# A change to a kernel

A Trainium2 kernel in Tile. Each change is traced through the code before it is run; then its result is given, and at the end why.

## The inputs

From the reference program:

~~~python
D_MODEL = 1024
BATCH = 1
SEQ = 512
DEPTH = 2
N_MIXERS = 2
N_ATTN_LAYERS = (DEPTH + 1) // 2
N_MLSTM_LAYERS = DEPTH // 2
DIL_CONFIGS = ((128, 1), (512, 4), (2048, 16))
N_GROUPS = len(DIL_CONFIGS)
ATTN_HEADS = 8
ATTN_HEAD_DIM = 128
ATTN_WIDTH = ATTN_HEADS * ATTN_HEAD_DIM
ATTN_IN_WIDTH = N_GROUPS * 3 * ATTN_WIDTH
ROT_DIM = ATTN_HEAD_DIM // 4
ROPE_THETA = 500000.0
BLOCK = 128
MLSTM_HEADS = 8
MLSTM_QK_DIM = D_MODEL // 2 // MLSTM_HEADS
MLSTM_V_DIM = D_MODEL // MLSTM_HEADS
QK_WIDTH = MLSTM_HEADS * MLSTM_QK_DIM
MLSTM_IN_WIDTH = 2 * QK_WIDTH + 2 * D_MODEL + 2 * MLSTM_HEADS
MLSTM_CHUNK = 64
CONV_WIDTH = 4
D_FF = -(-8 * D_MODEL // (3 * 256)) * 256
RMS_EPS = 1e-6
kernel_name = 'hybrid_dilated_attn_mlstm'
_drawn_inputs = setup_inputs
def setup_inputs(seed: int = 0) -> dict:
    key = jax.random.key(seed)
    ks = jax.random.split(key, 20)
    def dense(k, shape, fan_in):
        return jax.random.normal(k, shape, jnp.float32) * (fan_in ** -0.5)
    def gain(k, shape):
        return 1.0 + 0.05 * jax.random.normal(k, shape, jnp.float32)
    x = jax.random.normal(ks[0], (BATCH, SEQ, D_MODEL), jnp.float32)
    offset = jax.random.randint(ks[1], (BATCH, 1), 0, 4096, dtype=jnp.int32)
    positions = offset + jnp.arange(SEQ, dtype=jnp.int32)[None, :]
    return {
        'x': x,
        'positions': positions,
        'attn_norm': gain(ks[2], (N_ATTN_LAYERS, D_MODEL)),
        'attn_w_in': dense(ks[3], (N_ATTN_LAYERS, D_MODEL, ATTN_IN_WIDTH), D_MODEL),
        'attn_w_out': dense(ks[4], (N_ATTN_LAYERS, ATTN_WIDTH, D_MODEL), ATTN_WIDTH),
        'mlstm_norm': gain(ks[5], (N_MLSTM_LAYERS, D_MODEL)),
        'mlstm_w_in': dense(ks[6], (N_MLSTM_LAYERS, D_MODEL, MLSTM_IN_WIDTH), D_MODEL),
        'mlstm_conv_w': dense(ks[7], (N_MLSTM_LAYERS, CONV_WIDTH, 2 * QK_WIDTH), CONV_WIDTH),
        'mlstm_conv_b': 0.02 * jax.random.normal(ks[8], (N_MLSTM_LAYERS, 2 * QK_WIDTH), jnp.float32),
        'mlstm_ig_bias': 0.1 * jax.random.normal(ks[9], (N_MLSTM_LAYERS, MLSTM_HEADS), jnp.float32),
        'mlstm_fg_bias': 3.0 + 0.1 * jax.random.normal(ks[10], (N_MLSTM_LAYERS, MLSTM_HEADS), jnp.float32),
        'mlstm_head_gain': gain(ks[11], (N_MLSTM_LAYERS, D_MODEL)),
        'mlstm_w_out': dense(ks[12], (N_MLSTM_LAYERS, D_MODEL, D_MODEL), D_MODEL),
        'ffn_norm': gain(ks[13], (DEPTH, D_MODEL)),
        'ffn_w_in': dense(ks[14], (DEPTH, D_MODEL, 2 * D_FF), D_MODEL),
        'ffn_w_out': dense(ks[15], (DEPTH, D_FF, D_MODEL), D_FF),
        'final_norm': gain(ks[16], (D_MODEL,)),
    }
def setup_inputs(seed=0):
    import zlib
    import numpy as np
    out = dict(_drawn_inputs(seed))
    spreads = {}
    factors = {'attn_norm': 2.711,
     'mlstm_conv_b': 4.767,
     'mlstm_ig_bias': 200.0,
     'mlstm_fg_bias': 32.08,
     'mlstm_head_gain': 5.13}
    for name, (base, spread) in spreads.items():
        noise = np.random.default_rng([zlib.crc32(name.encode()), seed]).standard_normal(out[name].shape)
        drawn = base * np.exp(spread * noise) if base else spread * noise
        out[name] = jnp.asarray(drawn.astype(out[name].dtype))
    for name, factor in factors.items():
        out[name] = (out[name] * factor).astype(out[name].dtype)
    return out
~~~

## The kernel

This version passes the check below. Parts that the changes do not touch are left out, as marked.

~~~python
import itertools
import math
from contextlib import ExitStack
import numpy as np
import concourse.bass as bass
import concourse.tile as tile
from concourse import mybir
from concourse._compat import with_exitstack
F32 = mybir.dt.float32
F32R = mybir.dt.float32r
I32 = mybir.dt.int32
AF = mybir.ActivationFunctionType
ALU = mybir.AluOpType
AX = mybir.AxisListType
P = 128
SEQ = 512
D = 1024
KC = D // P
TB = SEQ // P
HEADS = 8
D_FF = 2816
FC = D_FF // P
EPS = 1e-6
NEG = -1e30
QK_SCALE = 128.0 ** -0.5
TWO_PI = 2.0 * math.pi
ROUND = 1.5 * 2.0 ** 23
# ... lines 28 to 30 left out
PT_BUFS = 4
W_BUFS = 3
SPLITS = [(0, 0), (0, 1), (1, 0)]
K_ID, K_MA, K_M2, K_GA, K_GB, K_MC, K_MB, K_INV, K_SGN, K_END = (
    0, 128, 384, 512, 640, 768, 772, 776, 777, 778)
def shape_constants():
# ... lines 37 to 49 left out
    c[:, K_INV] = np.tile(inv, 8)
    c[:, K_SGN] = np.where(np.arange(P) % 32 < 16, -1.0, 1.0)
    return c
@with_exitstack
def tile_hybrid_dilated_attn_mlstm(
# ... lines 55 to 57 left out
):
# ... lines 59 to 61 left out
    def pool(stack, name, **kw):
        return stack.enter_context(tc.tile_pool(name=name, bufs=1, **kw))
# ... lines 64 to 66 left out
    ps = pool(ctx, "psum", space=bass.MemoryType.PSUM)
    def tap(name, ap):
        if dbg is not None and name in dbg:
            nc.sync.dma_start(dbg[name], ap.bitcast(F32) if ap.dtype == F32R else ap)
    cst = cp.tile([P, K_END], F32, name="cst")
# ... lines 72 to 77 left out
    attn_rows = cp.tile([KC, P], F32, name="attn_rows")
    nc.scalar.dma_start(attn_rows, attn_norm.rearrange("a (r p) -> (a r) p", p=P))
    ones = cp.tile([P, P], F32, name="ones")
    nc.vector.memset(ones, 1.0)
    warm = cp.tile([P, 1], F32, name="warm")
    nc.scalar.activation(warm, ones[:, 0:1], AF.Sin)
    cols = cp.tile([P, 80], F32, name="cols")
    rows = cp.tile([80 - KC, P], F32, name="rows")
    row_of = {"attn": 0}
    def load_rows():
        r0 = KC
        nc.gpsimd.dma_start(cst[:, P:], consts[:, P:])
        for key, src in (
            ("mlstm", mlstm_norm[0:1]), ("ffn", ffn_norm), ("head", mlstm_head_gain[0:1]),
            ("convb", mlstm_conv_b[0:1]), ("convw", mlstm_conv_w[0]),
        ):
            flat = src.rearrange("a (r p) -> (a r) p", p=P)
            n = flat.shape[0]
            row_of[key] = r0
            nc.gpsimd.dma_start(rows[r0 - KC:r0 - KC + n, :], flat)
            r0 += n
    def transpose_rows():
        tp = ps.tile([P, 512], F32, tag="t", name="rowsT", bufs=1)
        nc.tensor.transpose(tp[:, :80 - KC], rows, ident[:80 - KC, :80 - KC])
        nc.vector.tensor_copy(cols[:, KC:], tp[:, :80 - KC])
    def col(key, i):
        return cols[:, row_of[key] + i:row_of[key] + i + 1]
    later = []
    tick = [0]
    order = itertools.count()
    def defer(n, fn):
        later.append((tick[0] + n, next(order), fn))
    def advance():
        tick[0] += 1
        run_deferred(lambda t: t <= tick[0])
    def run_deferred(due=lambda t: True):
        while True:
            ready = sorted((e for e in later if due(e[0])), key=lambda e: e[:2])
            if not ready:
                return
            later.remove(ready[0])
            ready[0][2]()
    def acc_tile(name):
        return ps.tile([P, 512], F32, tag="acc", name=name, bufs=3)
    def rsqrt_newton(tp_pool, v, n, name, y=None):
        if y is None:
            y = tp_pool.tile([P, n], F32, tag="rs_y%d" % n, name=name + "_y", bufs=2)
        a = tp_pool.tile([P, n], F32, tag="rs_a%d" % n, name=name + "_a", bufs=2)
        nc.vector.tensor_single_scalar(a.bitcast(I32), v.bitcast(I32), 1, op=ALU.arith_shift_right)
        nc.vector.tensor_scalar(y.bitcast(I32), a.bitcast(I32), -1, 0x5F3759DF, op0=ALU.mult, op1=ALU.add)
        for _ in range(3):
            nc.vector.scalar_tensor_tensor(a, y, -0.5, y, op0=ALU.mult, op1=ALU.mult)
            nc.vector.tensor_tensor(a, a, v, op=ALU.mult)
            nc.vector.scalar_tensor_tensor(y, a, 1.5, y, op0=ALU.add, op1=ALU.mult)
        return y
    def load_chunk(src, shape, name):
        n = int(np.prod(shape[1:]))
        view = lambda t: t[:, :n].rearrange("p (a b) -> p a b", a=shape[1])
        raw = wp.tile([P, 1024], F32, tag="wraw", name=name + "_w", bufs=W_BUFS)
        if isinstance(src, list):
            w = n // shape[1] // len(src)
            for i, s in enumerate(src):
                nc.sync.dma_start(view(raw)[:, :, i * w:(i + 1) * w], s)
        else:
            nc.sync.dma_start(view(raw), src)
        return raw, n, view, name
    def split_chunk(chunk):
        raw, n, view, name = chunk
        hi = wp.tile([P, 1024], F32R, tag="whi", name=name + "_h", bufs=W_BUFS)
        lo = wp.tile([P, 1024], F32R, tag="wlo", name=name + "_l", bufs=W_BUFS)
        nc.scalar.activation(hi[:, :n], raw[:, :n], AF.Copy)
        nc.vector.tensor_tensor(lo[:, :n], raw[:, :n], hi[:, :n].bitcast(F32), op=ALU.subtract)
        return view(hi), view(lo)
    def split_weights(src, shape, name):
        return split_chunk(load_chunk(src, shape, name))
    def weight_chunk(w2d, ch, c0, n, name):
        rows = slice(ch * 4 * P, (ch * 4 + n) * P)
        if isinstance(w2d, list):
            src = [w[rows, c:c + P].rearrange("(k p) n -> p k n", p=P) for w, c in w2d]
        else:
            src = w2d[rows, c0:c0 + 256].rearrange("(k p) n -> p k n", p=P)
        return load_chunk(src, [P, n, 256], name)
    def split_act(hi, lo, src, gain):
        if gain is None:
            nc.scalar.activation(hi, src, AF.Copy)
            nc.vector.tensor_tensor(lo, src, hi.bitcast(F32), op=ALU.subtract)
        else:
            nc.scalar.activation(hi, src, AF.Copy, scale=gain)
            nc.vector.scalar_tensor_tensor(lo, src, gain, hi.bitcast(F32), op0=ALU.mult, op1=ALU.subtract)
    def x_tiles(name):
        hi = [xp.tile([P, SEQ], F32R, tag="xh%d" % k, name="%s_h%d" % (name, k)) for k in range(KC)]
        lo = [xp.tile([P, SEQ], F32R, tag="xl%d" % k, name="%s_l%d" % (name, k)) for k in range(KC)]
        return hi, lo
    def project(pairs, w2d, c0, nk, evac, name, hook=None, ready=()):
        hi, lo = pairs
        acc = [acc_tile("%s_%d" % (name, m)) for m in range(2)]
        for ch in range((nk + 3) // 4):
            n = min(4, nk - 4 * ch)
            whl = ready[ch] if ready else split_chunk(weight_chunk(w2d, ch, c0, n, "%s_k%d" % (name, ch)))
            for m in range(2):
                for k in range(n):
                    kk = 4 * ch + k
                    for a, b in SPLITS:
                        nc.tensor.matmul(
                            acc[m], whl[a][:, k, m * P:(m + 1) * P], (hi, lo)[b][kk],
                            start=(kk == 0 and (a, b) == SPLITS[0]),
                            stop=(kk == nk - 1 and (a, b) == SPLITS[-1]))
                if 4 * ch + n == nk:
                    if hook is not None and m == 0:
                        hook()
                    evac(m, acc[m])
            advance()
    def project_tokens(pairs, w2d, c0, evac, name, tok=lambda t, tb: t[:, tb * P:(tb + 1) * P]):
        acc = [acc_tile("%s_%d" % (name, m)) for m in range(2)]
        for ch in range(KC // 4):
            whl = split_chunk(weight_chunk(w2d, ch, c0, 4, "%s_k%d" % (name, ch)))
            for m in range(2):
                for i in range(2):
                    for k in range(4):
                        kk = ch * 4 + k
                        for a, b in SPLITS:
                            nc.tensor.matmul(
                                acc[m][:, i * 256:(i + 1) * 256],
                                tok(pairs[a][kk], 2 * m + i), whl[b][:, k, :],
                                start=(kk == 0 and i == 0 and (a, b) == SPLITS[0]),
                                stop=(kk == KC - 1 and (a, b) == SPLITS[-1]),
                                skip_group_check=True)
                if ch == KC // 4 - 1:
                    evac(m, acc[m])
            advance()
    def transpose_into(dst_ps, i, src, n=P):
        nc.tensor.transpose(dst_ps[:, i * n:(i + 1) * n], src, ident)
    def inverse_rms(v, name, box=None):
        r = npl.tile([P, TB], F32, tag="rtok", name=name + "r", bufs=2)
        rbc = npl.tile([P, SEQ], F32, tag="rbc", name=name + "rbc")
        parts = {}
        def finish():
            nc.vector.tensor_scalar(v, v, 1.0 / D, EPS, op0=ALU.mult, op1=ALU.add)
            rsqrt_newton(npl, v, TB, name + "r", r)
            dg = parts["dg"] = npl.tile([P, SEQ], F32, tag="ssum", name=name + "dg")
            for tb in range(TB):
                nc.vector.tensor_scalar(dg[:, tb * P:(tb + 1) * P], ident, r[:, tb:tb + 1], None, op0=ALU.mult)
        def hook():
            bp = ps.tile([P, 512], F32, tag="t", name=name + "bc", bufs=1)
            nc.tensor.matmul(bp, ones, parts["dg"], start=True, stop=True)
            nc.vector.tensor_copy(rbc, bp)
        if box is None:
            finish()
        else:
            box["finish"] = finish
        return rbc, r, hook
    w_in = attn_w_in[0]
    hp = pool(ctx, "h")
    npl = pool(ctx, "norm")
    h = [hp.tile([P, SEQ], F32, name="h%d" % k) for k in range(KC)]
    with ExitStack() as actx:
        ap = pool(actx, "attn")
        first_w = []
        def tok_tile(name):
            return ap.tile([P, 2, SEQ], F32, tag="qk", name=name, bufs=8)
        xt = {}
        for hf in range(2):
# ... lines 240 to 244 left out
            first_w.append(weight_chunk(w_in, hf, 0, 4, "first%d" % hf))
        pair = x_tiles("xa")
        banks = [("s", 2), ("o", 2), ("s", 2), ("o", 2), ("t", 1), ("acc", 3), ("s", 2), ("o", 2)]
        xps = {}
        def x_in(k):
            tag, bufs = banks[k]
            tp = xps[k] = ps.tile([P, 512], F32, tag=tag, name="xT%d" % k, bufs=bufs)
            for tb in range(TB):
                transpose_into(tp, tb, xt[k // 4, tb // 2][:, tb % 2, (k % 4) * P:(k % 4 + 1) * P])
            if k == 0:
                tp0 = ps.tile([P, 512], F32, tag="t", name="arT", bufs=1)
                nc.tensor.transpose(tp0[:, :KC], attn_rows, ident[:KC, :KC])
                nc.vector.tensor_copy(cols[:, :KC], tp0[:, :KC])
            split_act(pair[0][k], pair[1][k], tp, col("attn", k))
        def x_keep(k):
            nc.vector.tensor_copy(h[k], xps[k])
# ... lines 261 to 274 left out
        ss = ap.tile([P, 2, TB], F32, name="x_ss")
        for hf in range(2):
            for tb in range(TB):
                sq = npl.tile([P, SEQ], F32, tag="sq", name="x_sq", bufs=2)
                nc.scalar.activation(sq, xt[hf, tb // 2][:, tb % 2, :], AF.Square, accum_out=ss[:, hf, tb:tb + 1])
        v = npl.tile([P, TB], F32, tag="rs_v4", name="xv", bufs=2)
        nc.vector.tensor_tensor(v, ss[:, 0], ss[:, 1], op=ALU.add)
        rbc, rtok, bc_hook = inverse_rms(v, "x")
        rdil = ap.tile([P, TB], F32, name="rdil")
        def dilated_rstd():
            ex = ap.tile([P, TB, 4], F32, name="rdil_ex")
            nc.vector.tensor_tensor(ex, rtok.unsqueeze(2).to_broadcast([P, TB, 4]),
                                    cst[:, K_MC:K_MC + 4].unsqueeze(1).to_broadcast([P, TB, 4]), op=ALU.mult)
            tp = ps.tile([P, 512], F32, tag="t", name="rdil_ps", bufs=1)
            nc.tensor.matmul(tp[:, :16], cst[:, K_GA:K_GA + P], ex.rearrange("p b c -> p (b c)"),
                             start=True, stop=True)
            ex2 = ap.tile([P, 4, TB], F32, name="rdil_ex2")
            nc.vector.tensor_tensor(ex2, tp[:, :16].rearrange("p (b c) -> p c b", b=TB),
                                    cst[:, K_MB:K_MB + 4].unsqueeze(1).to_broadcast([P, 4, TB]), op=ALU.mult)
            nc.vector.tensor_reduce(rdil, ex2, axis=AX.X, op=ALU.add)
        defer(5, transpose_rows)
        defer(5, dilated_rstd)
        R = 32
        cosn = ap.tile([R, SEQ], F32, name="cosn")
        sinn = ap.tile([R, SEQ], F32, name="sinn")
        cosp = ap.tile([R, SEQ], F32, name="cosp")
        sinp = ap.tile([R, SEQ], F32, name="sinp")
        def permuted(t):
            return t.rearrange("p (j c) -> p c j", c=4)
        def grouped(t):
            return t.rearrange("p (c j) -> p c j", c=4)
        posi = ap.tile([R, SEQ], I32, tag="rt", name="posi", bufs=2)
        nc.gpsimd.dma_start(posi, positions[0:1, :].to_broadcast([R, SEQ]))
        load_rows()
        def rope_tables():
            ang = ap.tile([R, SEQ], F32, tag="p0", name="ang", bufs=2)
            nc.vector.tensor_copy(ang, posi)
            nc.vector.tensor_scalar(ang, ang, cst[:R, K_INV:K_INV + 1], None, op0=ALU.mult)
            n = ap.tile([R, SEQ], F32, tag="p0", name="turns", bufs=2)
# ... lines 314 to 328 left out
        def rotate(t, cos, sin):
            sh = ap.tile([R, 2, SEQ], F32, tag="rt", name="rot", bufs=2)
            nc.vector.stream_shuffle(sh, t[:R], shift)
            cb = cos.unsqueeze(1).to_broadcast([R, 2, SEQ])
            sb = sin.unsqueeze(1).to_broadcast([R, 2, SEQ])
            nc.gpsimd.tensor_tensor(t[:R], t[:R], cb, op=ALU.mult)
            nc.vector.tensor_tensor(sh, sh, sb, op=ALU.mult)
            nc.vector.tensor_tensor(t[:R], t[:R], sh, op=ALU.add)
        o_heads = [ap.tile([P, SEQ], F32, name="oT%d" % k) for k in range(HEADS)]
        def attention_pair(pr):
            nm = "a%d" % pr
            mx = ap.tile([P, 3, 2, 4], F32, tag="mx", name=nm + "mx", bufs=2)
            own = ap.tile([P, 2, 2, 2, 4], F32, tag="own", name=nm + "own", bufs=2)
            oth = ap.tile([P, 2, 2, 2, 4], F32, tag="oth", name=nm + "oth", bufs=2)
            p0, p12, pts, vt = {}, {}, {}, []
            def scores(g, i, q, k):
                if g == 0:
                    p0[i] = ap.tile([P, 7, P], F32, tag="p0", name="%sp0_%d" % (nm, i), bufs=2)
                    for b2 in range(2):
                        sp = ps.tile([P, 512], F32, tag="s", name="%ss0" % nm, bufs=2)
# ... lines 349 to 360 left out
                else:
                    if g == 1:
                        p12[i] = ap.tile([P, 8, P], F32, tag="p12", name="%sp12_%d" % (nm, i), bufs=2)
                    sp = ps.tile([P, 512], F32, tag="s", name="%ss%d" % (nm, g), bufs=2)
# ... lines 365 to 370 left out
            def exponentials():
                nc.vector.tensor_copy(own[:, 0, 0], mx[:, 0])
                nc.vector.tensor_tensor(own[:, 0, 1], mx[:, 1], mx[:, 2], op=ALU.max)
                nb = ap.tile([P, 2, 2, 4], F32, tag="nb", name=nm + "nb", bufs=2)
                nc.vector.tensor_scalar(nb, own[:, 0], -QK_SCALE, None, op0=ALU.mult)
                dn = ap.tile([P, 2, 2, 4], F32, tag="dn", name=nm + "dn", bufs=2)
# ... lines 377 to 388 left out
            def exchange(o):
# ... lines 390 to 392 left out
                ex = ap.tile([P, 2, 2, 4, 4], F32, tag="ex", name=nm + "ex", bufs=2)
# ... lines 394 to 398 left out
                xps = ps.tile([P, 512], F32, tag="t", name=nm + "xps", bufs=1)
                nc.tensor.matmul(xps[:, :64], perm, ex.rearrange("p s i b c -> p (s i b c)"), start=True, stop=True)
                ex2 = ap.tile([P, 4, 4, 4], F32, tag="ex2", name=nm + "ex2", bufs=2)
# ... lines 402 to 406 left out
            def weigh():
                exchange(0)
                exchange(1)
                cf = ap.tile([P, 16], F32, tag="cf", name=nm + "cf", bufs=2)
                ee = ap.tile([P, 2, 16], F32, tag="ee", name=nm + "ee", bufs=2)
# ... lines 412 to 431 left out
            def transposes(i):
                pts[i] = []
                for src, n0, n1 in ((p0[i], 0, 4), (p0[i], 4, 7), (p12[i], 0, 4), (p12[i], 4, 8)):
                    tp = ps.tile([P, 512], F32, tag="s", name=nm + "pT", bufs=2)
                    for j in range(n0, n1):
                        transpose_into(tp, j - n0, src[:, j, :])
                    t = ap.tile([P, 512], F32, tag="pt", name=nm + "pTs", bufs=PT_BUFS)
                    w = (n1 - n0) * P
                    nc.scalar.activation(t[:, :w], tp[:, :w], AF.Copy)
                    pts[i].append(t)
            def values(i):
                pt = pts[i]
                hs = slice(i * P, (i + 1) * P)
                op = ps.tile([P, 512], F32, tag="o", name=nm + "o", bufs=2)
# ... lines 446 to 458 left out
            for g in range(3):
                base = g * 3 * D + pr * 256
                qk = []
                for part in range(2):
                    t = tok_tile("%sg%d_%s" % (nm, g, "qk"[part]))
                    def evac(m, acc, t=t, g=g):
                        if g == 0:
                            nc.vector.tensor_tensor(t[:, m, :], acc, rbc, op=ALU.mult)
                        else:
                            nc.vector.tensor_tensor(grouped(t[:, m, :]), permuted(acc), permuted(rbc), op=ALU.mult)
# ... lines 469 to 475 left out
                if pr == 0 and g == 0:
                    tap("q00", qk[0][:, 0, :])
                for i in range(2):
                    defer(2, lambda g=g, i=i, qk=qk: scores(g, i, *qk))
            defer(2, exponentials)
            late = 0 if pr == HEADS // 2 - 1 else 1
            defer(4 + late, weigh)
            defer(5 + late, lambda: transposes(0))
            defer(6 + late, lambda: values(0))
            defer(6 + late, lambda: transposes(1))
            defer(7 + late, lambda: values(1))
            for g in range(3):
                v = ap.tile([P, TB, 256], F32, tag="v", name="%sv%d" % (nm, g), bufs=4)
                vt.append(v)
                def evac_v(m, acc, v=v, g=g):
                    for i in range(2):
                        tb = 2 * m + i
                        nc.scalar.activation(v[:, tb, :], acc[:, i * 256:(i + 1) * 256], AF.Copy,
                                             scale=(rdil if g else rtok)[:, tb:tb + 1])
                kw = dict(tok=lambda t, c: permuted(t)[:, c, :]) if g else {}
                project_tokens(pair, w_in, g * 3 * D + 2 * D + pr * 256, evac_v, "%sg%dv" % (nm, g), **kw)
        for pr in range(HEADS // 2):
            attention_pair(pr)
        pair = x_tiles("ao")
        for k in range(HEADS - 2):
            split_act(pair[0][k], pair[1][k], o_heads[k], None)
        run_deferred()
        tap("o0", o_heads[0])
        for k in range(HEADS - 2, HEADS):
            split_act(pair[0][k], pair[1][k], o_heads[k], None)
    def add_to_h(c):
        def evac(m, acc):
            nc.vector.tensor_tensor(h[2 * c + m], acc, h[2 * c + m], op=ALU.add)
        return evac
    def out_project(pairs, w2d, nk, name):
        for c in range(KC // 2):
            project(pairs, w2d, c * 256, nk, add_to_h(c), "%s%d" % (name, c))
    out_project(pair, attn_w_out[0], KC, "awo")
    tap("h1", h[0])
    def norm(key, k0, name):
        pair = x_tiles(name)
        ssum = npl.tile([P, SEQ], F32, tag="ssum", name=name + "ssum")
        for k in range(KC):
            split_act(pair[0][k], pair[1][k], h[k], col(key, k0 + k))
            if k == 0:
                nc.scalar.activation(ssum, h[k], AF.Square)
            else:
                sq = npl.tile([P, SEQ], F32, tag="sq", name=name + "sq", bufs=2)
                nc.scalar.activation(sq, h[k], AF.Square)
                nc.vector.tensor_tensor(ssum, ssum, sq, op=ALU.add)
        v = npl.tile([P, TB], F32, tag="rs_v4", name=name + "v", bufs=2)
        box = {}
        def sums():
            sp = ps.tile([P, 512], F32, tag="t", name=name + "ss", bufs=1)
            for tb in range(TB):
                nc.tensor.matmul(sp[:, tb:tb + 1], ssum[:, tb * P:(tb + 1) * P], ones[:, 0:1],
                                 start=True, stop=True)
            nc.vector.tensor_copy(v, sp[:, :TB])
            box["finish"]()
        rbc, r, hook = inverse_rms(v, name, box)
        defer(1, sums)
        return pair, rbc, r, hook
    def ffn_in(layer, fp, pair, rbc, hook):
        wi = ffn_w_in[layer]
        ah = [fp.tile([P, SEQ], F32R, name="f%dah%d" % (layer, j)) for j in range(FC)]
        al = [fp.tile([P, SEQ], F32R, name="f%dal%d" % (layer, j)) for j in range(FC)]
        for j in range(FC):
            nm = "f%dj%d" % (layer, j)
            box = {}
            def evac(m, acc, j=j, nm=nm, box=box):
                t = fp.tile([P, SEQ], F32, tag="gu%d" % m, name=nm + "gu", bufs=2)
                nc.vector.tensor_tensor(t, acc, rbc, op=ALU.mult)
                if m == 0:
                    nc.scalar.activation(t, t, AF.Silu)
                    box["g"] = t
                else:
                    nc.gpsimd.tensor_tensor(t, t, box["g"], op=ALU.mult)
                    split_act(ah[j], al[j], t, None)
            project(pair, [(wi, j * P), (wi, D_FF + j * P)], 0, KC, evac, nm, hook=None if j else hook)
        return ah, al
    pair, rbc, _, hook = norm("ffn", 0, "n1")
    with ExitStack() as fctx:
        fp = pool(fctx, "ffn0")
        a = ffn_in(0, fp, pair, rbc, hook)
        tap("rbc1", rbc)
        out_project(a, ffn_w_out[0], FC, "fo")
    tap("h2", h[0])
    pair, rbc, rtok, hook = norm("mlstm", 0, "n2")
    w_in2 = mlstm_w_in[0]
    with ExitStack() as mctx:
        mp = pool(mctx, "mlstm")
        H = HEADS
        blk = lambda t: t.rearrange("p (b s) -> p b s", b=TB)
        FB = 32 * (TB - 1) + H
        def y_tile(k, name):
            return mp.tile([P, SEQ], F32, tag="my%d" % k, name=name)
        qk = [mp.tile([P, SEQ], F32, name="mqk%d" % k) for k in range(KC)]
        pre = [mp.tile([P, SEQ + 3], F32, name="pre%d" % i) for i in range(2)]
        for t in pre:
            nc.gpsimd.memset(t[:, 0:3], 0.0)
        def project_qk(c, hook=None):
            def evac(m, acc):
                nc.vector.tensor_tensor(pre[m][:, 3:], acc, rbc, op=ALU.mult)
            project(pair, w_in2, c * 256, KC, evac, "mqk%d" % c, hook=hook)
        def convolve(c):
            for m in range(2):
                j = 2 * c + m
                u = mp.tile([P, SEQ], F32, tag="conv", name="conv%d" % j, bufs=2)
                nc.vector.tensor_scalar(u, pre[m][:, 0:SEQ], col("convw", j), None, op0=ALU.mult)
                for w in range(1, 4):
                    nc.vector.scalar_tensor_tensor(u, pre[m][:, w:w + SEQ], col("convw", w * KC + j), u,
                                                   op0=ALU.mult, op1=ALU.add)
                nc.scalar.activation(qk[j], u, AF.Silu, bias=col("convb", j))
        graw = mp.tile([P, KC, 2 * H], F32, name="graw")
        nc.scalar.dma_start(graw, w_in2[:, 3 * D:3 * D + 2 * H].rearrange("(k p) n -> p k n", p=P))
        bias2 = mp.tile([H, 2], F32, name="gbias")
        nc.scalar.dma_start(bias2[:, 0:1], mlstm_ig_bias.rearrange("o h -> h o"))
        nc.scalar.dma_start(bias2[:, 1:2], mlstm_fg_bias.rearrange("o h -> h o"))
        sel = mp.tile([32 + H, H, P], F32R, name="sel")
        nc.gpsimd.memset(sel.bitcast(F32), 0.0)
        for p_ in (0, 32):
            s = slice(p_, p_ + H)
            nc.vector.tensor_copy(sel[s], ident[s, s].unsqueeze(2).to_broadcast([H, H, P]))
        gacc = acc_tile("gates")
        def gates():
            gh = wp.tile([P, KC, P], F32R, tag="whi", name="gates_h", bufs=W_BUFS)
            nc.gpsimd.memset(gh.bitcast(F32), 0.0)
            for o in range(2):
                s = slice(32 * o, 32 * o + H)
                w = graw[:, :, o * H:(o + 1) * H]
                nc.scalar.activation(gh[:, :, s], w, AF.Copy)
                nc.vector.tensor_tensor(gh[:, :, 64 + 32 * o:64 + 32 * o + H], w, gh[:, :, s].bitcast(F32),
                                        op=ALU.subtract)
            for k in range(KC):
                for b_ in range(2):
                    nc.tensor.matmul(gacc, gh[:, k, :], pair[b_][k], start=(k == 0 and b_ == 0),
                                     stop=(k == KC - 1 and b_ == 1))
        defer(1, gates)
        fblk = mp.tile([FB, P], F32, name="fblk")
        eblk = mp.tile([FB, P], F32, name="eblk")
        zblk = mp.tile([FB, P], F32, name="zblk")
        z2blk = mp.tile([FB, P], F32, name="z2blk")
        nc.gpsimd.memset(fblk, 0.0)
        keep, carry, ig, lf, t0, bl, mt = (y_tile(7 - i, "row%d" % i)[:H] for i in range(7))
        nc.gpsimd.memset(keep, 1.0)
        nc.gpsimd.memset(blk(keep)[:, :, 0:1], 0.0)
        nc.gpsimd.memset(carry, 0.0)
        mneg = mp.tile([32 + H, SEQ], F32R, name="mneg")
        nc.gpsimd.memset(mneg.bitcast(F32), 0.0)
        project_qk(0, hook)
        ve = nc.vector
        for t_, p_ in ((lf, 32), (t0, 96)):
            ve.tensor_tensor(t_, gacc[p_:p_ + H, :], rbc[p_:p_ + H, :], op=ALU.mult)
        for b in range(TB):
            ve.scalar_tensor_tensor(fblk[32 * b:32 * b + H], blk(lf)[:, b], bias2[:, 1:2], blk(t0)[:, b],
                                    op0=ALU.add, op1=ALU.add)
        ve.scalar_tensor_tensor(eblk, fblk, -1.0, fblk, op0=ALU.mult, op1=ALU.min)
        nc.scalar.activation(eblk, eblk, AF.Exp)
        for t_, p_ in ((ig, 0), (t0, 64)):
            ve.tensor_tensor(t_, gacc[p_:p_ + H, :], rbc[p_:p_ + H, :], op=ALU.mult)
        ve.scalar_tensor_tensor(ig, ig, bias2[:, 0:1], t0, op0=ALU.add, op1=ALU.add)
        ve.tensor_scalar(zblk, eblk, 2.0, None, op0=ALU.add)
        ve.reciprocal(zblk, zblk)
        ve.tensor_tensor(zblk, zblk, eblk, op=ALU.mult)
        ve.tensor_tensor(z2blk, zblk, zblk, op=ALU.mult)
        ve.tensor_scalar(eblk, z2blk, -2.0 / 17, -2.0 / 15, op0=ALU.mult, op1=ALU.add)
        ve.tensor_tensor(eblk, eblk, z2blk, op=ALU.mult)
        for c in (13, 11, 9, 7, 5, 3):
            ve.scalar_tensor_tensor(eblk, eblk, -2.0 / c, z2blk, op0=ALU.add, op1=ALU.mult)
        ve.scalar_tensor_tensor(eblk, eblk, -2.0, zblk, op0=ALU.add, op1=ALU.mult)
        for b in range(TB):
            s = slice(32 * b, 32 * b + H)
            ve.scalar_tensor_tensor(blk(lf)[:, b], fblk[s], 0.0, eblk[s], op0=ALU.min, op1=ALU.add)
        tap("lf", lf)
        ve.tensor_tensor_scan(bl, keep, lf, 0.0, op0=ALU.mult, op1=ALU.add)
        ve.tensor_tensor(ig, ig, bl, op=ALU.subtract)
        ve.tensor_copy(blk(carry)[:, 1:, 0:1], blk(bl)[:, :TB - 1, P - 1:P])
        ve.tensor_tensor_scan(mt, carry, ig, 0.0, op0=ALU.add, op1=ALU.max)
        ve.tensor_scalar(mneg[:H], mt, -1.0, None, op0=ALU.mult)
        ve.scalar_tensor_tensor(mneg[32:32 + H], mt, -1.0, mneg[:H].bitcast(F32), op0=ALU.mult, op1=ALU.subtract)
        emn = lf
        ve.tensor_tensor(emn, mt, bl, op=ALU.add)
        tap("mm", emn)
        nc.scalar.activation(emn, emn, AF.Exp, scale=-1.0)
        npair = TB * (TB + 1) // 2
        brow = mp.tile([H, npair, P], F32, name="brow")
        bcol = mp.tile([P, npair + TB, H], F32, name="bcol")
        pidx = {}
        i = 0
        for kb in range(TB):
            for qb in range(kb, TB):
                pidx[kb, qb] = i
                if qb == kb:
                    nc.gpsimd.tensor_copy(brow[:, i], ig[:, kb * P:(kb + 1) * P])
                else:
                    nc.gpsimd.tensor_scalar(brow[:, i], brow[:, i - 1], bl[:, qb * P - 1:qb * P], None, op0=ALU.add)
                i += 1
        def exponents():
            tp = ps.tile([P, 512], F32, tag="t", name="bT", bufs=1)
            for i in range(npair):
                nc.tensor.transpose(tp[:, i * H:(i + 1) * H], brow[:, i], ident[:H, :H])
            for b in range(TB):
                i = npair + b
                nc.tensor.transpose(tp[:, i * H:(i + 1) * H], emn[:, b * P:(b + 1) * P], ident[:H, :H])
            nc.vector.tensor_copy(bcol.rearrange("p a b -> p (a b)"), tp[:, :(npair + TB) * H])
        convolve(0)
        for c in range(1, KC // 2):
            project_qk(c)
            convolve(c)
        tap("mq0", qk[0])
        stacks = {}
        def stack(p):
            ql = mp.tile([P, SEQ], F32R, tag="ql", name="ql%d" % p, bufs=2)
            for i in range(2):
                own, oth = slice(i * 64, i * 64 + 64), slice(64 - i * 64, 128 - i * 64)
                q, k = qk[p][own], qk[4 + p][own]
                ks = mp.tile([P, SEQ], F32R, tag="ks%d" % i, name="ks%d_%d" % (p, i), bufs=2)
                qs = mp.tile([P, SEQ], F32R, tag="qs%d" % i, name="qs%d_%d" % (p, i), bufs=2)
                nc.scalar.activation(ks[own], k, AF.Copy)
                nc.vector.tensor_tensor(ks[oth], k, ks[own].bitcast(F32), op=ALU.subtract)
                nc.scalar.activation(qs[own], q, AF.Copy)
                nc.scalar.activation(qs[oth], q, AF.Copy)
                nc.vector.tensor_tensor(ql[own], q, qs[own].bitcast(F32), op=ALU.subtract)
                stacks[2 * p + i] = (ks, qs, ks[own], ql[own])
        vaug = mp.tile([P, TB, H, P + 1], F32, name="vaug")
        for tb in range(TB):
            nc.gpsimd.memset(vaug[:, tb, :, P:P + 1], 1.0)
        y = [None] * H
        sms, nums, yts = {}, {}, {}
        def weights(hh):
            nm = "m%d" % hh
            ks, qs, khi, qlo = stacks[hh]
            nb = ps.tile([P, 512], F32, tag="t", name=nm + "nb", bufs=1)
            nc.tensor.matmul(nb, sel[:, hh, :], mneg, start=True, stop=True)
            tmp = mp.tile([P, TB, P], F32, tag="dtmp", name=nm + "d", bufs=2)
            nc.vector.tensor_tensor(tmp, blk(nb), mask_causal_t.unsqueeze(1).to_broadcast([P, TB, P]), op=ALU.add)
            sm = []
            for kb in range(TB):
                w = SEQ - kb * P
                e = mp.tile([P, w], F32, tag="e%d" % kb, name=nm + "e", bufs=2)
                bias = lambda qb: bcol[:, pidx[kb, qb], hh:hh + 1]
                nc.scalar.activation(e[:, :P], tmp[:, kb, :], AF.Exp, bias=bias(kb))
                for qb in range(kb + 1, TB):
                    o = (qb - kb) * P
                    nc.scalar.activation(e[:, o:o + P], nb[:, qb * P:(qb + 1) * P], AF.Exp, bias=bias(qb))
                sp = ps.tile([P, 512], F32, tag="s", name=nm + "s", bufs=2)
                nc.tensor.matmul(sp[:, :w], ks[:, kb * P:(kb + 1) * P], qs[:, kb * P:], start=True, stop=False)
                nc.tensor.matmul(sp[:, :w], khi[:, kb * P:(kb + 1) * P], qlo[:, kb * P:], start=False, stop=True)
                nc.vector.scalar_tensor_tensor(e, sp[:, :w], 0.125, e, op0=ALU.mult, op1=ALU.mult)
                sm.append(e)
            sms[hh] = sm
        def numerators(hh):
            nm = "m%d" % hh
            sm = sms[hh]
            num = [ps.tile([P, 512], F32, tag="o", name=nm + "num", bufs=2) for _ in range(2)]
            nv = lambda qb: num[qb // 2][:, (qb % 2) * 256:(qb % 2) * 256 + P + 1]
            for qb in range(TB):
                for kb in range(qb + 1):
                    o = (qb - kb) * P
                    nc.tensor.matmul(nv(qb), sm[kb][:, o:o + P], vaug[:, kb, hh, :],
                                     start=(kb == 0), stop=(kb == qb))
            rr = mp.tile([P, TB], F32, tag="rr", name=nm + "rr", bufs=2)
            aa = mp.tile([P, TB], F32, tag="aa", name=nm + "aa", bufs=2)
            s2 = mp.tile([P, TB], F32, tag="s2", name=nm + "s2", bufs=2)
            for t in range(2):
                den = num[t].rearrange("p (a b) -> p a b", a=2)[:, :, P]
                nc.vector.tensor_copy(rr[:, 2 * t:2 * t + 2], den)
            nc.vector.scalar_tensor_tensor(aa, rr, -1.0, rr, op0=ALU.mult, op1=ALU.max)
            nc.vector.tensor_tensor(aa, aa, bcol[:, npair:, hh], op=ALU.max)
            nc.vector.reciprocal(rr, aa)
            for qb in range(TB):
                junk = mp.tile([P, P], F32, tag="junk", name=nm + "j", bufs=2)
                nc.scalar.activation(junk, nv(qb)[:, :P], AF.Square, scale=rr[:, qb:qb + 1],
                                     accum_out=s2[:, qb:qb + 1])
            nc.vector.tensor_scalar(s2, s2, 1.0 / P, EPS, op0=ALU.mult, op1=ALU.add)
            rq = rsqrt_newton(mp, s2, TB, nm + "rq")
            nc.vector.tensor_tensor(rr, rr, rq, op=ALU.mult)
            yt = mp.tile([P, SEQ], F32, tag="yt", name=nm + "yt", bufs=2)
            for qb in range(TB):
                nc.vector.tensor_scalar(yt[:, qb * P:(qb + 1) * P], nv(qb)[:, :P], rr[:, qb:qb + 1], None,
                                        op0=ALU.mult)
            yts[hh] = yt
        def outputs(hh):
            tp = ps.tile([P, 512], F32, tag="t", name="m%dyT" % hh, bufs=1)
            for qb in range(TB):
                transpose_into(tp, qb, yts[hh][:, qb * P:(qb + 1) * P])
            y[hh] = y_tile(hh, "y%d" % hh)
            nc.scalar.activation(y[hh], tp, AF.Copy)
        exponents()
        stack(0)
        for hh, at in enumerate((0, 1, 3, 5, 6, 8, 9, 11)):
            if hh % 2 == 0 and hh:
                defer(at - 2, lambda hh=hh: stack(hh // 2))
            defer(at, lambda hh=hh: weights(hh))
            defer(at + 3, lambda hh=hh: numerators(hh))
            defer(at + 4, lambda hh=hh: outputs(hh))
        for pr in range(H // 2):
            def evac_v(m, acc, pr=pr):
                for i in range(2):
                    tb = 2 * m + i
                    nc.scalar.activation(
                        vaug[:, tb, 2 * pr:2 * pr + 2, 0:P],
                        acc[:, i * 256:(i + 1) * 256].rearrange("p (h d) -> p h d", h=2),
                        AF.Copy, scale=rtok[:, tb:tb + 1])
            project_tokens(pair, w_in2, D + pr * 256, evac_v, "mv%d" % pr)
        ypair = x_tiles("yo")
        hg = mp.tile([P, H], F32, name="halfgain")
        nc.vector.tensor_scalar(hg, cols[:, row_of["head"]:row_of["head"] + H], 0.5, None, op0=ALU.mult)
        for c in range(KC // 2):
            def evac(m, acc, c=c):
                j = 2 * c + m
                t = mp.tile([P, SEQ], F32, tag="conv", name="og%d" % j, bufs=2)
                nc.vector.tensor_tensor(t, acc, rbc, op=ALU.mult)
                nc.scalar.activation(t, t, AF.Tanh, scale=0.5)
                nc.vector.scalar_tensor_tensor(y[j], t, 1.0, y[j], op0=ALU.add, op1=ALU.mult)
            project(pair, w_in2, 2 * D + c * 256, KC, evac, "mo%d" % c)
        run_deferred()
        tap("y0", y[0])
        for j in range(H):
            split_act(ypair[0][j], ypair[1][j], y[j], hg[:, j:j + 1])
    out_project(ypair, mlstm_w_out[0], KC, "mwo")
    tap("h3", h[0])
    pair, rbc, _, hook = norm("ffn", KC, "n3")
    with ExitStack() as fctx:
        fp = pool(fctx, "ffn1")
        gbc = fp.tile([P, D], F32, name="gbc")
        nc.gpsimd.dma_start(gbc, final_norm.unsqueeze(0).to_broadcast([P, D]))
        a = ffn_in(1, fp, pair, rbc, hook)
        ht = [[None, None] for _ in range(TB)]
        for tb in range(TB):
            for n in range(2):
                i = tb * 2 + n
                tp = ps.tile([P, 512], F32, tag="t", name="hT%d" % i, bufs=1)
                for k in range(4):
                    transpose_into(tp, k, h[4 * n + k][:, tb * P:(tb + 1) * P])
                t = xp.tile([P, SEQ], F32, tag="xh%d" % i, name="ht%d" % i)
                nc.scalar.activation(t, tp, AF.Copy)
                ht[tb][n] = t
        wo = ffn_w_out[1]
        NCH = FC // 2
        fss = fp.tile([P, TB, 3], F32, name="fss")
        nc.gpsimd.memset(fss, 0.0)
        tail = 3
        for n in range(2):
            acc = ([acc_tile("fin%d" % i) for i in range(3)] + [ps.tile([P, 512], F32, tag="t", name="fin3", bufs=1)]
                   if n == 0 else
                   [ps.tile([P, 512], F32, tag=tg, name="fin4", bufs=2) for tg in ("s", "s", "o", "o")]
# ... lines 823 to 826 left out
            def mm(whl, ch, i, tb, cs):
                for k in range(2):
                    kk = 2 * ch + k
                    for a_, b_ in SPLITS:
                        nc.tensor.matmul(acc[i][:, cs], a[a_][kk][:, tb * P:(tb + 1) * P], whl[b_][:, k, cs],
                                         start=(kk == 0 and (a_, b_) == SPLITS[0]),
                                         stop=(kk == FC - 1 and (a_, b_) == SPLITS[-1]))
            def load(ch):
                src = wo[ch * 2 * P:(ch + 1) * 2 * P, n * 512:(n + 1) * 512].rearrange("(k p) n -> p k n", p=P)
                return split_weights(src, [P, 2, 512], "fw%d_%d" % (n, ch))
            for ch in range(NCH - tail):
                whl = load(ch)
# ... lines 839 to 841 left out
            for at, tb, cs in tiles:
                for i in range(tail):
                    mm(last[i], NCH - tail + i, at, tb, cs)
                t = ht[tb][n][:, cs]
                nc.vector.tensor_tensor(t, acc[at][:, cs], t, op=ALU.add)
                junk = npl.tile([P, SEQ], F32, tag="sq", name="fsq", bufs=2)
                part = n + (cs.start > 0)
                nc.scalar.activation(junk[:, cs], t, AF.Square, accum_out=fss[:, tb, part:part + 1])
                nc.gpsimd.tensor_tensor(t, t, gbc[:, n * 512 + cs.start:n * 512 + cs.stop], op=ALU.mult)
                if n == 1 and cs.stop == 512:
                    v = npl.tile([P, 1], F32, tag="rs_v1", name="fv%d" % tb, bufs=2)
# ... lines 853 to 855 left out
                    t0, t1 = ht[tb]
                    nc.scalar.activation(t0, t0, AF.Copy, scale=r)
                    nc.scalar.dma_start(out[tb * P:(tb + 1) * P, 0:512], t0)
                    nc.vector.tensor_scalar(t1, t1, r, None, op0=ALU.mult)
                    nc.sync.dma_start(out[tb * P:(tb + 1) * P, 512:1024], t1)
_INS = ['x', 'positions', 'attn_norm', 'attn_w_in', 'attn_w_out', 'mlstm_norm', 'mlstm_w_in',
        'mlstm_conv_w', 'mlstm_conv_b', 'mlstm_ig_bias', 'mlstm_fg_bias', 'mlstm_head_gain',
        'mlstm_w_out', 'ffn_norm', 'ffn_w_in', 'ffn_w_out', 'final_norm']
def kernel(**inputs):
# ... lines 865 to 870 left out
    for name, a in feed:
        arrays[f"in_{name}_dram"] = a
        args.append(nc.dram_tensor(f"in_{name}_dram", a.shape, mybir.dt.from_np(a.dtype), kind="ExternalInput").ap())
    args.append(nc.dram_tensor("out_0_dram", (1, SEQ, D), F32, kind="ExternalOutput").ap())
    with _tile.TileContext(nc) as tc:
        tile_hybrid_dilated_attn_mlstm(tc, *args)
    r = _run(nc, [arrays], core_ids=[0])
    return r.results[0]["out_0_dram"]
~~~

## The check

Each version is built for the chip and then run in the instruction-level simulator with its race detector on. The run must end, and the outputs must be finite and agree with the reference within bounds. A version can fail by a data race, a semaphore race, a deadlock, NaN or inf, wrong values, a read of memory that it has not written, or a refusal by the build. The simulator fills memory that was never written with NaN and refuses most reads of bytes that still belong to an earlier tile. Tile gives a tile its slot at its first write; tiles of one tag take their slots in the order in which the code first writes them, while other ready work may be reordered; a deadlock over slots is found when the kernel is built. The race detector takes semaphore waits and drains, with what follows from them, as order. Queue order serves between TensorE's matmuls and transposes, except in the row-tile case below; on another engine it does not order a compute instruction's write after an earlier compute instruction's read, whatever the distance. It also counts as data races, when nothing orders them, two engines on one PSUM bank and 32-partition quadrant, reads included; two matmuls from different row tiles of one tiling mode into one bank and quadrant; and two Pool instructions in which different Q7 cores both read or both write the same 16 partitions, the cores being counted from each operand's start partition. A wait on an engine's compute instruction covers its earlier compute instructions. Most reads of SBUF or PSUM bytes last written under another tensor's name are refused, padding included.

## Change 1, to the kernel above

~~~diff
--- before.py
+++ after.py
@@ -142,6 +142,9 @@
             nc.sync.dma_start(view(raw), src)
         return raw, n, view, name
     def split_chunk(chunk):
+        with tc.high_priority(offset=30):
+            return split_chunk_(chunk)
+    def split_chunk_(chunk):
         raw, n, view, name = chunk
         hi = wp.tile([P, 1024], F32R, tag="whi", name=name + "_h", bufs=W_BUFS)
         lo = wp.tile([P, 1024], F32R, tag="wlo", name=name + "_l", bufs=W_BUFS)
@@ -586,6 +589,18 @@
                     nc.vector.scalar_tensor_tensor(u, pre[m][:, w:w + SEQ], col("convw", w * KC + j), u,
                                                    op0=ALU.mult, op1=ALU.add)
                 nc.scalar.activation(qk[j], u, AF.Silu, bias=col("convb", j))
+        vaug = mp.tile([P, TB, H, P + 1], F32, name="vaug")
+        for tb in range(TB):
+            nc.gpsimd.memset(vaug[:, tb, :, P:P + 1], 1.0)
+        def project_v(pr):
+            def evac(m, acc):
+                for i in range(2):
+                    tb = 2 * m + i
+                    nc.scalar.activation(
+                        vaug[:, tb, 2 * pr:2 * pr + 2, 0:P],
+                        acc[:, i * 256:(i + 1) * 256].rearrange("p (h d) -> p h d", h=2),
+                        AF.Copy, scale=rtok[:, tb:tb + 1])
+            project_tokens(pair, w_in2, D + pr * 256, evac, "mv%d" % pr)
         graw = mp.tile([P, KC, 2 * H], F32, name="graw")
         nc.scalar.dma_start(graw, w_in2[:, 3 * D:3 * D + 2 * H].rearrange("(k p) n -> p k n", p=P))
         bias2 = mp.tile([H, 2], F32, name="gbias")
@@ -610,7 +625,6 @@
                 for b_ in range(2):
                     nc.tensor.matmul(gacc, gh[:, k, :], pair[b_][k], start=(k == 0 and b_ == 0),
                                      stop=(k == KC - 1 and b_ == 1))
-        defer(1, gates)
         fblk = mp.tile([FB, P], F32, name="fblk")
         eblk = mp.tile([FB, P], F32, name="eblk")
         zblk = mp.tile([FB, P], F32, name="zblk")
@@ -622,7 +636,10 @@
         nc.gpsimd.memset(carry, 0.0)
         mneg = mp.tile([32 + H, SEQ], F32R, name="mneg")
         nc.gpsimd.memset(mneg.bitcast(F32), 0.0)
-        project_qk(0, hook)
+        base = tick[0]
+        project_v(0)
+        gates()
+        hook()
         ve = nc.vector
         for t_, p_ in ((lf, 32), (t0, 96)):
             ve.tensor_tensor(t_, gacc[p_:p_ + H, :], rbc[p_:p_ + H, :], op=ALU.mult)
@@ -666,9 +683,9 @@
             for qb in range(kb, TB):
                 pidx[kb, qb] = i
                 if qb == kb:
-                    nc.gpsimd.tensor_copy(brow[:, i], ig[:, kb * P:(kb + 1) * P])
+                    ve.tensor_copy(brow[:, i], ig[:, kb * P:(kb + 1) * P])
                 else:
-                    nc.gpsimd.tensor_scalar(brow[:, i], brow[:, i - 1], bl[:, qb * P - 1:qb * P], None, op0=ALU.add)
+                    ve.tensor_scalar(brow[:, i], brow[:, i - 1], bl[:, qb * P - 1:qb * P], None, op0=ALU.add)
                 i += 1
         def exponents():
             tp = ps.tile([P, 512], F32, tag="t", name="bT", bufs=1)
@@ -678,11 +695,7 @@
                 i = npair + b
                 nc.tensor.transpose(tp[:, i * H:(i + 1) * H], emn[:, b * P:(b + 1) * P], ident[:H, :H])
             nc.vector.tensor_copy(bcol.rearrange("p a b -> p (a b)"), tp[:, :(npair + TB) * H])
-        convolve(0)
-        for c in range(1, KC // 2):
-            project_qk(c)
-            convolve(c)
-        tap("mq0", qk[0])
+        project_v(1)
         stacks = {}
         def stack(p):
             ql = mp.tile([P, SEQ], F32R, tag="ql", name="ql%d" % p, bufs=2)
@@ -697,9 +710,6 @@
                 nc.scalar.activation(qs[oth], q, AF.Copy)
                 nc.vector.tensor_tensor(ql[own], q, qs[own].bitcast(F32), op=ALU.subtract)
                 stacks[2 * p + i] = (ks, qs, ks[own], ql[own])
-        vaug = mp.tile([P, TB, H, P + 1], F32, name="vaug")
-        for tb in range(TB):
-            nc.gpsimd.memset(vaug[:, tb, :, P:P + 1], 1.0)
         y = [None] * H
         sms, nums, yts = {}, {}, {}
         def weights(hh):
@@ -761,23 +771,21 @@
                 transpose_into(tp, qb, yts[hh][:, qb * P:(qb + 1) * P])
             y[hh] = y_tile(hh, "y%d" % hh)
             nc.scalar.activation(y[hh], tp, AF.Copy)
-        exponents()
-        stack(0)
-        for hh, at in enumerate((0, 1, 3, 5, 6, 8, 9, 11)):
-            if hh % 2 == 0 and hh:
-                defer(at - 2, lambda hh=hh: stack(hh // 2))
-            defer(at, lambda hh=hh: weights(hh))
-            defer(at + 3, lambda hh=hh: numerators(hh))
-            defer(at + 4, lambda hh=hh: outputs(hh))
-        for pr in range(H // 2):
-            def evac_v(m, acc, pr=pr):
-                for i in range(2):
-                    tb = 2 * m + i
-                    nc.scalar.activation(
-                        vaug[:, tb, 2 * pr:2 * pr + 2, 0:P],
-                        acc[:, i * 256:(i + 1) * 256].rearrange("p (h d) -> p h d", h=2),
-                        AF.Copy, scale=rtok[:, tb:tb + 1])
-            project_tokens(pair, w_in2, D + pr * 256, evac_v, "mv%d" % pr)
+        def at_tick(t, fn):
+            defer(base + t - tick[0], fn)
+        at_tick(8, exponents)
+        for p, t in enumerate((8, 11, 14, 17)):
+            at_tick(t, lambda p=p: stack(p))
+        for hh, t in enumerate((9, 10, 12, 13, 15, 16, 18, 19)):
+            at_tick(t, lambda hh=hh: weights(hh))
+            at_tick(t + 3, lambda hh=hh: numerators(hh))
+            at_tick(t + 4, lambda hh=hh: outputs(hh))
+        for c in (0, 2, 1, 3):
+            project_qk(c)
+            convolve(c)
+        tap("mq0", qk[0])
+        project_v(2)
+        project_v(3)
         ypair = x_tiles("yo")
         hg = mp.tile([P, H], F32, name="halfgain")
         nc.vector.tensor_scalar(hg, cols[:, row_of["head"]:row_of["head"] + H], 0.5, None, op0=ALU.mult)
~~~

### Trace

1. The diff, in order.
 - `split_chunk` becomes a wrapper that calls `split_chunk_` inside `tc.high_priority(offset=30)`. It touches tags `whi` and `wlo` (3 slots each).
 - `vaug`, its ones-column memsets and `project_v(pr)` move up in front of the gate loads. They touch `vaug` [128, 4, 8, 129] and tag `acc`.
 - `defer(1, gates)` goes away.
 - `project_qk(0, hook)` is replaced by `base = tick[0]`, `project_v(0)`, `gates()`, `hook()`. This touches `gacc`, `rtok`, `rbc` and tags `acc` and `t`.
 - The `brow` copies and adds move from GpSimd to VectorE.
 - `convolve(0)` and the loop over c = 1..3 leave their place, and `project_v(1)` stands there.
 - The old `vaug` block goes.
 - The tail of immediate `exponents()` and `stack(0)`, relative defers and four value projections becomes `at_tick` entries, then `project_qk`/`convolve` for c in (0, 2, 1, 3), then `project_v(2)` and `project_v(3)`.

2. Priority wrapper. It returns `split_chunk_(chunk)`, so the pair `view(hi), view(lo)` still reaches its callers. The order in which `whi` tiles are first written in code is not altered by it. The tile written by `gates()` shares that tag and has 8 x 128 = 1024 elements, the size of the others. Its last readers are the 16 gate matmuls, which wait only on `pair` and `graw`, so the slot does come free again.

3. Does `project_v(0)` read `rtok` before anyone writes it? `norm` ends with `defer(1, sums)`, so `sums` is due at base+1. `project_tokens` runs KC // 4 = 2 chunks. After chunk 0, `advance()` makes the tick base+1 and runs `sums`, which calls `box["finish"]()`; that runs `rsqrt_newton(..., r)` and fills `parts["dg"]`. The evacuation comes at `if ch == KC // 4 - 1`, in chunk 1, so `scale=rtok[:, tb:tb + 1]` is read after its write. The chunk's own `advance()` then makes base+2.

4. PSUM tag `acc`, 3 slots. `gacc` is declared first, but the first writes go mv0_0, mv0_1, gates, mv1_0. The two mv0 tiles have evacuations that need only `r`. `gacc` takes the third slot. mv1_0 and mv1_1 take the slots of mv0_0 and mv0_1, and the later mqk0_0 takes that of `gacc`, whose readers (the four `gacc[p_:p_ + H, :]` products) need `rbc`. `hook()` is called before them and writes `rbc` from `parts["dg"]`, set in step 3. No circle appears. The four `project_tokens` groups in each pair of banks use `start` only for `kk == 0 and i == 0`, so the half with i = 1 finds cleared bits in the same bank and overwrites them, which fits the zero-region rule that the Trainium skill gives under "PSUM — Partial Sum Buffer".

5. `brow` on VectorE. `ve.tensor_copy` and `ve.tensor_scalar` with the pointer scalar `bl[:, qb * P - 1:qb * P]` are legal SBUF operations on 8 partitions starting at 0. `brow[:, i - 1]` is written one instruction earlier on the same engine; Tile places the wait for that dependence. This hunk holds.

6. Now the tick arithmetic. `at_tick(t, fn)` calls `defer(base + t - tick[0], fn)`, and `defer` stores `tick[0] + n`, so the due time is exactly base+t. Advances from `base` on:
 - `project_v(0)`: 1, 2.
 - `gates()`, `hook()`: none.
 - `project_v(1)`: 3, 4.
 - `at_tick` registrations happen at 4.
 - `project_qk(0)`: nk = 8 gives (8 + 3) // 4 = 2 chunks, so 5, 6. Then `convolve(0)` writes `qk[0]` and `qk[1]`.
 - `project_qk(2)`: 7, 8. Then `convolve(2)` writes j = 4, 5.
 - `project_qk(1)`: 9, 10, then qk[2], qk[3].
 - `project_qk(3)`: 11, 12, then qk[6], qk[7].
 - `project_v(2)`: 13, 14. `project_v(3)`: 15, 16.
 - The output gates mo0..mo3: 17 to 24.

7. Is each `stack(p)` issued after both tiles it reads? It reads `q, k = qk[p][own], qk[4 + p][own]`. `stack(0)` is due at 8 and needs qk[0] and qk[4]. The tick becomes 8 in the last `advance()` of `project`, which stands inside the `for ch` loop and after `evac(m, acc[m])`. `run_deferred(lambda t: t <= tick[0])` takes entries with t <= 8, so `exponents` and then `stack(0)` are traced there, before `project` returns. `convolve(2)` is the next statement in the outer loop, after that return.

8. Does anything else write `qk[4]` earlier? `qk` is allocated by `mp.tile([P, SEQ], F32, name="mqk%d" % k)` with no memset. Its only writer is `nc.scalar.activation(qk[j], u, AF.Silu, ...)` in `convolve`; `evac` in `project_qk` writes only `pre[m][:, 3:]`. So `nc.scalar.activation(ks[own], k, AF.Copy)` for p = 0 reads `qk[4][0:64]` with no earlier writer in the program. Tile derives dependences from traced order, so the later Silu becomes a write after this read, not a producer for it. The scheduling priority cannot turn that round. `ks[oth]` reads the same unwritten bytes.

9. Rest of the stacks. `stack(1)` at 11 needs qk[1] and qk[5], both convolved before tick 9. `stack(2)` at 14 needs qk[2] (after 10) and qk[6] (after 12). `stack(3)` at 17 needs qk[3] and qk[7], also ready. Only p = 0 is one tick early.

10. `exponents` at 8 reads `brow` and `emn`, written before `project_v(1)`; `weights(0)` at 9 reads `bcol` after that. The row tiles in tags my1 to my7 are last read by then, and `outputs(1)`, the first write of y in those tags, comes at 14. `numerators` for heads 4 and 5 at 18 and 19 follow `project_v(2)`, done at 14; heads 6 and 7 at 21 and 22 follow `project_v(3)`. For the output gates, y[6] arrives at 22 and y[7] at 23, and mo3 evacuates after tick 23, so its reads have writers.

11. Weighing. One certain fault stands: at tick base+8, `stack(0)` reads `qk[4]` before `convolve(2)` has written it, on every schedule. The bytes were never written under that name; they are unwritten or left from an earlier pool, and the read would be refused or give NaN. Other printed places close. The omitted parts of `weights` and the other functions do not enter this count. The forecast is a failure by reading unwritten memory, with NaN as the less likely report.

Verdict before the run: it reads memory that it has not written, or goes out of bounds (chance of passing: 4 in 100).

### Result

The version read memory that it had not written, or went out of bounds.

~~~text
RuntimeError: Attempt to read data for sbuf tensor mqk4_6990 (id: 832) accessed memory that's potentially conflicting with
  - f0ah4_4585 (line 543, id: 511)
~~~

## Trying a fix

Steps 7 and 8 found this fault. `mqk4_6990` is `qk[4]`; its bytes were last written as `f0ah4_4585`, a tile of the closed pool `ffn0`. A repair must trace `stack(0)` after `convolve(2)`, yet before `weights(0)`; tick 9, registered first, supplies both.

~~~diff
--- before.py
+++ after.py
@@ -775,5 +775,5 @@
             defer(base + t - tick[0], fn)
         at_tick(8, exponents)
-        for p, t in enumerate((8, 11, 14, 17)):
+        for p, t in enumerate((9, 11, 14, 17)):
             at_tick(t, lambda p=p: stack(p))
         for hh, t in enumerate((9, 10, 12, 13, 15, 16, 18, 19)):
~~~

Tick 9 falls in the first chunk of `project_qk(1)`, after `convolve(2)` has written `qk[4]`. The entry of `stack(0)` is registered before that of `weights(0)`, so it runs first within the tick. The two-slot tags keep their order: `stack(2)` at 14 follows `weights(1)` at 10. The remaining risk is a race that the refused read hid, or a slot fault that the new order makes; no such fault shows in the printed ticks. Chance of passing: 88 in 100.

The patched version passed the check.

The run confirms that `stack(0)` at tick 9 follows its producer, and it ends without a race, slot or value fault, though the patched version was not run on a chip. The patch cures the fault and keeps the rest of the change, the priority wrapper included. It gives up one tick of the early start of `stack(0)`. Calling `convolve(c)` from the last evacuation of `project_qk`, before its `advance()`, would also trace the write before `stack(0)`; that form was not run.

## Why change 1 failed

A read takes its producer from the code traced before it, so a write traced later only waits for that read. This order comes from Tile; the refusal of bytes last written under another tensor's name comes from the check. In the original kernel every `convolve` preceded the immediate `stack(0)`.

A chip would be harmed (not run): the program has no write before the copy, so heads 0 and 1 would score with leftover bytes as keys.

The trace in hindsight. The forecast was right. Steps 6 to 8 decided it: the tick count, the `advance()` inside `project`, and the lone writer of `qk[4]`.

Two side claims fail. Step 2 says that the gate matmuls "wait only on `pair` and `graw`". They also need the Pool memset of `gh` and a free `acc` slot for `gacc`; step 4 handles that slot, so the conclusion is unhurt. Step 11 speaks of omitted parts of `weights`, but that function is printed in full; the tick count does not depend on this.

The counts of steps 6, 9 and 10 hold when recounted. The refused read, not NaN, was the report, as step 11 forecast. The patched version keeps the priority wrapper, the early `project_v`, `brow` on VectorE and the later ticks. Its pass agrees with the conclusions of steps 2 to 5, 9 and 10, though no run tested any of these hunks alone.

To carry over. When immediate calls become entries due at a tick, count the ticks and check that everything the entry reads is written in the code traced before the `advance()` that runs it, or by an entry that this `advance()` runs first. That `advance()` may stand inside another call: here it is the last one of `project`, and the statement after that call, `convolve`, is the writer.
